# A change to a kernel

A Trainium2 kernel in Tile. Each change is traced through the code before it is run; then its result is given, and at the end why.

## The inputs

From the reference program:

~~~python
D_MODEL = 1024
BATCH = 1
SEQ = 1024
DEPTH = 1
N_META = 16
CHUNK = 128
RET_HEADS = 4
RET_DK = 128
RET_DV = 128
DSA_HEADS = 8
DSA_DH = 64
IDX_HEADS = 8
IDX_DH = 64
TOPK_MAX = 256
D_FF = 4 * D_MODEL
N_BUCKETS = 32
MAX_DISTANCE = 128
ROPE_BASE = 10000.0
EPS = 1e-6
NEG = -1e30
RET_W = RET_HEADS * RET_DV
DSA_W = DSA_HEADS * DSA_DH
D_MIX = RET_W + DSA_W
COL_SIZES = (RET_HEADS * RET_DK, RET_HEADS * RET_DK, RET_W, RET_W,
             DSA_W, DSA_DH, DSA_DH, IDX_HEADS * IDX_DH, IDX_DH, IDX_HEADS)
D_IN = sum(COL_SIZES)
SPLIT_POINTS = tuple(int(v) for v in np.cumsum(COL_SIZES)[:-1])
kernel_name = "hymba_retention_dsa_hybrid"
_drawn_inputs = setup_inputs
def setup_inputs(seed: int = 0) -> dict:
    key = jax.random.key(seed)
    ks = jax.random.split(key, 12)
    f32 = jnp.float32
    nrm = lambda k, s: jax.random.normal(k, s, dtype=f32)
    return {
        "x": nrm(ks[0], (BATCH, SEQ, D_MODEL)),
        "meta_tokens": nrm(ks[1], (N_META, D_MODEL)),
        "norm1_w": 1.0 + 0.02 * nrm(ks[2], (DEPTH, D_MODEL)),
        "w_in": nrm(ks[3], (DEPTH, D_MODEL, D_IN)) * D_MODEL ** -0.5,
        "ret_norm_w": 1.0 + 0.02 * nrm(ks[4], (DEPTH, RET_W)),
        "q_norm_w": 1.0 + 0.02 * nrm(ks[5], (DEPTH, DSA_DH)),
        "k_norm_w": 1.0 + 0.02 * nrm(ks[6], (DEPTH, DSA_DH)),
        "rel_bias": 0.5 * nrm(ks[7], (N_BUCKETS, DSA_HEADS)),
        "w_out": nrm(ks[8], (DEPTH, D_MIX, D_MODEL)) * D_MIX ** -0.5,
        "norm2_w": 1.0 + 0.02 * nrm(ks[9], (DEPTH, D_MODEL)),
        "w_ff1": nrm(ks[10], (DEPTH, D_MODEL, D_FF)) * D_MODEL ** -0.5,
        "w_ff2": nrm(ks[11], (DEPTH, D_FF, D_MODEL)) * D_FF ** -0.5,
    }
def setup_inputs(seed=0):
    import zlib
    import numpy as np
    out = dict(_drawn_inputs(seed))
    spreads = {}
    factors = {'norm1_w': 2.797, 'ret_norm_w': 6.895, 'q_norm_w': 8.0, 'k_norm_w': 8.0, 'norm2_w': 3.298}
    for name, (base, spread) in spreads.items():
        noise = np.random.default_rng([zlib.crc32(name.encode()), seed]).standard_normal(out[name].shape)
        drawn = base * np.exp(spread * noise) if base else spread * noise
        out[name] = __import__('jax').numpy.asarray(drawn.astype(out[name].dtype))
    for name, factor in factors.items():
        out[name] = (out[name] * factor).astype(out[name].dtype)
    return out
~~~

## The kernel

This version passes the check below. Parts that the changes do not touch are left out, as marked.

~~~python
from contextlib import ExitStack
import numpy as np
import concourse.bass as bass
import concourse.tile as tile
from concourse import mybir
from concourse._compat import with_exitstack
F32 = mybir.dt.float32
F32R = mybir.dt.float32r
BF = mybir.dt.bfloat16
I32 = mybir.dt.int32
AF = mybir.ActivationFunctionType
ALU = mybir.AluOpType
PSUM = bass.MemoryType.PSUM
DRAM = bass.MemoryType.DRAM
D = 1024
T = 1024
NM = 16
NB = 8
NK = NM + T
FF = 4096
NF = FF // 128
EPS = 1e-6
BIG = 1e30
TOPK = 256
RQ, RK, RV, RG, DQ, DK, DV, IQ, IK, IW = 0, 512, 1024, 1536, 2048, 2560, 2624, 2688, 3200, 3264
WIN = 272
WB = 9
SCRATCH = 1024
def shape_constants():
# ... lines 30 to 48 left out
    gam = [float(np.exp(lg[h] * 128)) for h in range(4)]
    L = WIN + 127
# ... lines 51 to 54 left out
    hot = np.zeros((32, L), np.float32)
    hot[bucket, np.arange(L)] = -1.0
    hot[31] += 1.0
    ident = np.eye(128, dtype=np.float32)
    pack = np.concatenate([a.reshape(128, -1) for a in (cos, sin, dec, vec)], axis=1)
    return ident, np.ascontiguousarray(pack), hot, gam
def chunks(n, c0=0):
    k = -(-n // 512)
    out = []
    for j in range(k):
        a, b = (n * j // k) // 2 * 2, (n * (j + 1) // k) // 2 * 2
        out.append((c0 + a, b - a))
    return out
@with_exitstack
def layer(ctx, tc, x, meta, norm1_w, w_in, ret_w, q_w, k_w, rel, w_out, norm2_w, w1, w2,
          ident_d, pack_d, hot_d, out, gam, dbg=None):
    nc = tc.nc
    dbg = dbg or (lambda name, ap: None)
    const = ctx.enter_context(tc.tile_pool(name="const", bufs=1))
    wp = ctx.enter_context(tc.tile_pool(name="wp", bufs=1))
    small = ctx.enter_context(tc.tile_pool(name="small", bufs=2))
    keep = ExitStack()
    kp_ = keep.enter_context(tc.tile_pool(name="keep", bufs=1, side="right"))
    stage = ExitStack()
    big = stage.enter_context(tc.tile_pool(name="p1", bufs=1))
    pp = ctx.enter_context(tc.tile_pool(name="pp", bufs=2, space=PSUM))
    dr = ctx.enter_context(tc.tile_pool(name="dr", bufs=1, space=DRAM))
    def psA():
        return pp.tile([128, 512], F32, tag="A", name="psA", bufs=3)
    def psB():
        return pp.tile([128, 512], F32, tag="R", name="psB", bufs=5)
    psC = psD = psB
    def page(name):
        return big.tile([128, 4, 512], F32R, tag="pg", name=name, bufs=8)
    nbuf = {"row": 3, "jk": 2}
    def row(name):
        return big.tile([128, NK], F32, tag="row", name=name, bufs=nbuf["row"])
    jk = {}
    def junk():
        return jk["act"]
    def junk_v():
        return jk["dve"]
    def bcast(src, n):
        return bass.AP(tensor=src.tensor, offset=src.offset, ap=[[0, 128], [1, n]])
    ident = const.tile([128, 128], F32, name="ident")
    nc.sync.dma_start(ident, ident_d)
    nrow = const.tile([128, D], F32, name="nrow", tag="nrow")
    nc.sync.dma_start(nrow, bcast(norm1_w, D))
    nhalf = const.tile([128, 9], F32, name="nhalf")
    nc.vector.memset(nhalf, -0.5)
    epst = {}
    for f in (1.0, 4.0, 64.0):
        epst[f] = const.tile([128, 9], F32, name=f"eps{int(f)}")
        nc.vector.memset(epst[f], EPS * f)
    def rsqrt(ms, k, f=1.0, P=128):
        y = small.tile([128, k], F32, name="rs_y", tag=f"rsy{k}", bufs=6)
        nc.gpsimd.tensor_tensor(y[:P], ms, epst[f][:P, :k], op=ALU.add)
        nc.gpsimd.tensor_tensor(y[:P], y[:P], nhalf[:P, :k], op=ALU.pow)
        return y
    def norm_T(src, P, dst):
        ss = small.tile([128, 1], F32, name="ss")
        nc.scalar.activation(junk()[:P, :D], src, AF.Square, scale=D ** -0.5, accum_out=ss[:P])
        r = rsqrt(ss[:P], 1, 1.0, P)
        u = row("u")
        nc.vector.scalar_tensor_tensor(u[:P, :D], src, r[:P], nrow[:P], op0=ALU.mult, op1=ALU.mult)
        for dg in range(2):
            tp = psB().rearrange("p (a b) -> p a b", a=4)
            for a in range(4):
                d = 4 * dg + a
                nc.tensor.transpose(tp[:, a, :P], u[:P, 128 * d:128 * d + 128], ident[:P, :P])
            hi, lo = dst(dg)
            nc.scalar.activation(hi, tp[:, :, :P], AF.Copy)
            nc.vector.tensor_tensor(lo, tp[:, :, :P], hi.bitcast(F32), op=ALU.subtract)
    ikh = big.tile([128, NK], F32R, name="ikh")
    ikl = big.tile([128, NK], F32R, name="ikl")
    iqt = [big.tile([128, 8, 128], F32R, name=f"iq{k}") for k in range(2)]
    for e in ("act", "dve", "top"):
        jk[e] = big.tile([128, NK], BF, name=f"jk_{e}")
    uth = [[page(f"uh{t}{g}") for g in range(2)] for t in range(2)]
    utl = [[page(f"ul{t}{g}") for g in range(2)] for t in range(2)]
    umh = const.tile([128, 8, NM], F32R, name="umh")
    uml = const.tile([128, 8, NM], F32R, name="uml")
    def load_x(b):
        xt = row("xt")
        nc.sync.dma_start(xt[:, :D], x[128 * b:128 * b + 128, :])
        return xt
    def split(raw, n, eng=None):
        hi = wp.tile([128, n], F32R, tag="wh", name="wh", bufs=WB)
        lo = wp.tile([128, n], F32R, tag="wl", name="wl", bufs=WB)
        shp = hi if len(raw.shape) == 2 else hi.rearrange("p (a b) -> p a b", a=raw.shape[1])
        shl = lo if len(raw.shape) == 2 else lo.rearrange("p (a b) -> p a b", a=raw.shape[1])
        nc.scalar.activation(shp, raw, AF.Copy)
        (eng or nc.gpsimd).tensor_tensor(shl, raw, shp.bitcast(F32), op=ALU.subtract)
        return hi, lo
    def load_cols(src, slices, d0=0, nd=8, eng=None):
        n = sum(w for _, w in slices)
        hs, ls = [], []
        for d in range(d0, d0 + nd, 2):
            raw = wp.tile([128, 2, n], F32, tag="wr", name="wr", bufs=3)
            w = slices[0][1]
            step = slices[1][0] - slices[0][0] if len(slices) > 1 else 0
            if len(slices) > 2:
                for j in range(2):
                    a = bass.AP(tensor=src.tensor, offset=src[128 * (d + j):, slices[0][0]:].offset,
                                ap=[[src.shape[1], 128], [step, len(slices)], [1, w]])
                    nc.sync.dma_start(raw[:, j].rearrange("p (s w) -> p s w", w=w), a)
            else:
                c = 0
                for s, w in slices:
                    nc.sync.dma_start(raw[:, :, c:c + w],
                                      src[128 * d:128 * d + 256, s:s + w].rearrange("(j p) w -> p j w", p=128))
                    c += w
            for j in range(2):
                h, l = split(raw[:, j], n, eng)
                hs.append(h)
                ls.append(l)
        return hs, ls
    def u_sl(b, d):
        if b == 8:
            return umh[:, d, :], uml[:, d, :]
        o = 128 * (b % 4)
        return uth[b // 4][d // 4][:, d % 4, o:o + 128], utl[b // 4][d // 4][:, d % 4, o:o + 128]
    def proj(ps, b, hs, ls, c0, n):
        P = NM if b == 8 else 128
        for d in range(8):
            uh, ul = u_sl(b, d)
            wh, wl = hs[d][:, c0:c0 + n], ls[d][:, c0:c0 + n]
            nc.tensor.matmul(ps[:P, :n], uh, wh, start=d == 0, stop=False)
            nc.tensor.matmul(ps[:P, :n], ul, wh, start=False, stop=False)
            nc.tensor.matmul(ps[:P, :n], uh, wl, start=False, stop=d == 7)
    def do_norm1(b):
        if b == 8:
            xm = row("xt")
            nc.sync.dma_start(xm[:NM, :D], meta)
            norm_T(xm[:NM, :D], NM, lambda g: (umh[:, 4 * g:4 * g + 4, :], uml[:, 4 * g:4 * g + 4, :]))
        else:
            o = 128 * (b % 4)
            xt = load_x(b)
            norm_T(xt[:, :D], 128, lambda g: (uth[b // 4][g][:, :, o:o + 128], utl[b // 4][g][:, :, o:o + 128]))
    NS = 200
    kn = kp_.tile([128, 9, 64], F32, name="kn")
    vv = kp_.tile([128, 9, 128], F32R, name="vv")
    absw = const.tile([128, NB, 8], F32, name="absw")
    sgnw = const.tile([128, NB, 8], F32, name="sgnw")
    w8 = const.tile([128, NB, 8], F32, name="w8")
    kss = const.tile([128, 9], F32, name="kss")
    nc.vector.memset(kss, 1.0)
    def small_proj(b, hs, ls):
        P = NM if b == 8 else 128
        ps = psA()
        proj(ps, b, hs, ls, 0, NS)
        s = big.tile([128, NS], F32, name="smp", tag="smp", bufs=3)
# ... lines 207 to 216 left out
        return s
    def stacks(tp, n, k0, hi, lo, sign):
        k = slice(k0, k0 + n)
        for a in (slice(0, 64), slice(64, 128)):
            nc.scalar.activation(hi[a, k], tp[0:64, :n], AF.Copy, scale=sign)
        for a in (slice(0, 64), slice(64, 128)):
            nc.vector.scalar_tensor_tensor(lo[a, k], tp[0:64, :n], sign, hi[0:64, k].bitcast(F32),
                                           op0=ALU.mult, op1=ALU.subtract)
    def key_T(srcs, k0, hi, lo, sign=1.0):
        tp = psB()
        n = 0
        for s, P in srcs:
            nc.tensor.transpose(tp[0:64, n:n + P], s, ident[:P, :P])
            n += P
        stacks(tp, n, k0, hi, lo, sign)
    ncol = [NM + 128 * (i + 1) for i in range(NB)]
    sc = [None] * NB
    def sc_tile(i, shape, dt, name):
        return kp_.tile(shape, dt, tag=f"sc{i}", name=name)
    def load_small():
        sh, sl = [], []
        lo8 = big.tile([128, 8, NS], F32R, tag="pk", name="wsl")
        for g in range(4):
            raw = wp.tile([128, 2, NS], F32, tag="wr", name="wrs", bufs=3)
            for c, w0, w in ((0, IK, 72), (72, DK, 128)):
                nc.sync.dma_start(raw[:, :, c:c + w], w_in[256 * g:256 * g + 256, w0:w0 + w].rearrange("(j p) w -> p j w", p=128))
            for j in range(2):
                hi = big.tile([128, NS], F32R, tag=("t1", "t2", "ro", "qkT")[g], name="wsh", bufs=2)
                lo = lo8[:, 2 * g + j]
                nc.scalar.activation(hi, raw[:, j], AF.Copy)
                nc.gpsimd.tensor_tensor(lo, raw[:, j], hi.bitcast(F32), op=ALU.subtract)
                sh.append(hi)
                sl.append(lo)
        return sh, sl
    def index_q(b):
        ps = psA()
        proj(ps, b, ih, il, 0, 512)
        nat = wp.tile([128, 512], F32, tag="rl", name="nat", bufs=2)
        nc.scalar.activation(nat, ps, AF.Copy, scale=0.125)
        tp = psB()
        for c in range(4):
            nc.tensor.transpose(tp[:, 128 * c:128 * c + 128], nat[:, 128 * c:128 * c + 128], ident)
        st = iqt[b % 2]
        t4 = tp.rearrange("p (c n) -> p c n", c=4)
        q4 = st.rearrange("p (c e) n -> p c e n", e=2)
        for e in range(2):
            a, z = (slice(0, 64), slice(64, 128)) if e == 0 else (slice(64, 128), slice(0, 64))
            nc.scalar.activation(q4[a, :, e], t4[a], AF.Copy)
            nc.vector.tensor_tensor(q4[z, :, e], t4[a], q4[a, :, e].bitcast(F32), op=ALU.subtract)
        return st
    def index(i, st):
        sc[i] = sc_tile(i, [128, ncol[i]], F32, "sc")
        for h in range(8):
            for c0, w in chunks(ncol[i]):
                dst = sc[i][:, c0:c0 + w]
                ps = psC()
                nc.tensor.matmul(ps[:, :w], st[:, h], ikh[:, c0:c0 + w], start=True, stop=False)
                nc.tensor.matmul(ps[:, :w], st[:, h], ikl[:, c0:c0 + w], start=False, stop=True)
                r = big.tile([128, 512], F32, tag="oh", name="rl", bufs=3)
                nc.scalar.activation(r[:, :w], ps[:, :w], AF.Relu, scale=absw[:, i, h:h + 1])
                if h == 0:
                    nc.vector.tensor_scalar(dst, r[:, :w], sgnw[:, i, h:h + 1], None, op0=ALU.mult)
                else:
                    nc.vector.scalar_tensor_tensor(dst, r[:, :w], sgnw[:, i, h:h + 1], dst, op0=ALU.mult, op1=ALU.add)
        diag = sc[i][:, ncol[i] - 128:]
        nc.gpsimd.affine_select(diag, diag, pattern=[[-1, 128]], compare_op=ALU.is_ge, fill=-BIG,
                                base=0, channel_multiplier=1)
    do_norm1(0)
    sh, sl = load_small()
    do_norm1(1)
    do_norm1(8)
    ih, il = load_cols(w_in, [(IQ, 512)])
    s8 = small_proj(8, sh, sl)
    key_T([(s8[:NM, 0:64], NM)], 0, ikh, ikl)
    for b in range(NB):
        if b + 2 < NB:
            do_norm1(b + 2)
        sb = small_proj(b, sh, sl)
        key_T([(sb[:, 0:64], 128)], NM + 128 * b, ikh, ikl)
        if b:
            index(b, index_q(b))
    sc[0] = sc_tile(0, [128, ncol[0]], F32, "sc")
    pk = big.tile([128, pack_d.shape[1]], F32, name="pk", tag="pk")
    nc.sync.dma_start(pk, pack_d)
    cosT = pk[:, 0:576].rearrange("p (b c) -> p b c", b=9)
    sinT = pk[:, 576:1152].rearrange("p (b c) -> p b c", b=9)
    decT = pk[:, 1152:1664].rearrange("p (h c) -> p h c", h=4)
    vecs = pk[:, 1664:1676].rearrange("p (k h) -> p k h", k=3)
    kgain = const.tile([128, 64], F32, name="kgain")
    nc.sync.dma_start(kgain, bcast(k_w, 64))
    qgain = const.tile([128, 64], F32, name="qgain")
    nc.sync.dma_start(qgain, bcast(q_w, 64))
    rgain = big.tile([128, 512], F32, name="rgain")
    nc.sync.dma_start(rgain, bcast(ret_w, 512))
    dbg("sc7", sc[7])
    yrd = dr.tile([128, NB, 512], F32, name="yrd")
    qd = dr.tile([128, NB, 512], F32, name="qd")
    def rotate(ps, P, b, nqk, name):
        src = ps[:P, 0:128 * nqk].rearrange("p (q s c) -> p q s c", q=nqk, s=2)
        t1 = big.tile([128, 2, 2, 64], F32, name="t1", tag="t1", bufs=2)
        t2 = big.tile([128, 2, 2, 64], F32, name="t2", tag="t2", bufs=2)
        nc.vector.tensor_tensor(t1[:P, :nqk], src, cosT[:P, b, None, None, :].to_broadcast([P, nqk, 2, 64]), op=ALU.mult)
        nc.vector.tensor_tensor(t2[:P, :nqk], src, sinT[:P, b, None, None, :].to_broadcast([P, nqk, 2, 64]), op=ALU.mult)
        ro = big.tile([128, 2, 2, 64], F32, name="ro", tag="ro", bufs=2)
        nc.gpsimd.tensor_tensor(ro[:P, :nqk, 0], t1[:P, :nqk, 0], t2[:P, :nqk, 1], op=ALU.subtract)
        nc.gpsimd.tensor_tensor(ro[:P, :nqk, 1], t1[:P, :nqk, 1], t2[:P, :nqk, 0], op=ALU.add)
        return ro.rearrange("p q s c -> p q (s c)")
    for h in range(4):
        hs, ls = load_cols(w_in, [(RQ + 128 * h, 128), (RK + 128 * h, 128), (RV + 128 * h, 128), (RG + 128 * h, 128)])
        ps = psA()
        proj(ps, 8, hs, ls, 128, 256)
        km = rotate(ps, NM, 8, 1, "km")
        vm = big.tile([128, 128], F32, name="vm", tag="vz", bufs=2)
        nc.scalar.activation(vm[:NM], ps[:NM, 128:256], AF.Copy, scale=vecs[:NM, 2, h:h + 1])
        pd = psD()
        nc.tensor.matmul(pd[:, 0:128], km[:NM, 0], vm[:NM], start=True, stop=True)
        S = big.tile([128, 128], F32, name="S", tag="S", bufs=2)
        nc.scalar.activation(S, pd[:, 0:128], AF.Copy)
        for t in range(2):
            ssr = small.tile([128, 4], F32, name="ssr")
            oh = big.tile([128, 4, 128], F32, name="oh", tag="oh", bufs=3)
            fg = big.tile([128, 4, 128], F32, name="fg", tag="fg", bufs=2)
            for q in range(4):
                c = 4 * t + q
                ps = psA()
                proj(ps, c, hs, ls, 0, 512)
                ro = rotate(ps, 128, c, 2, "ro")
                vz = big.tile([128, 128], F32, name="vz", tag="vz", bufs=2)
                nc.scalar.activation(vz, ps[:, 256:384], AF.Copy, scale=vecs[:, 1, h:h + 1])
                th = big.tile([128, 128], F32, name="th", tag="th", bufs=2)
                nc.scalar.activation(th, ps[:, 384:512], AF.Tanh, scale=0.5)
                gs = big.tile([128, 128], F32, name="gs", tag="gs", bufs=2)
                nc.vector.tensor_tensor(gs, ps[:, 384:512], rgain[:, 128 * h:128 * h + 128], op=ALU.mult)
                nc.vector.scalar_tensor_tensor(fg[:, q], th, 1.0, gs, op0=ALU.add, op1=ALU.mult)
                tp = psB()
                nc.tensor.transpose(tp[:, 0:128], ro[:, 0], ident)
                nc.tensor.transpose(tp[:, 128:256], ro[:, 1], ident)
                qkT = big.tile([128, 256], F32, name="qkT", tag="qkT", bufs=2)
                nc.scalar.activation(qkT, tp[:, 0:256], AF.Copy)
                p1 = psD()
                nc.tensor.matmul(p1[:, 0:128], qkT[:, 128:256], qkT[:, 0:128], start=True, stop=True)
                if c < 7:
                    nc.tensor.matmul(p1[:, 128:256], ro[:, 1], vz, start=True, stop=True)
                sm = big.tile([128, 128], F32, name="sm", tag="sm", bufs=2)
                nc.vector.tensor_tensor(sm, p1[:, 0:128], decT[:, h], op=ALU.mult)
                p2 = psD()
                nc.tensor.matmul(p2[:, 0:128], sm, vz, start=True, stop=False)
                nc.tensor.matmul(p2[:, 0:128], qkT[:, 0:128], S, start=False, stop=True)
                if c < 7:
                    Sn = big.tile([128, 128], F32, name="S", tag="S", bufs=2)
                    nc.vector.scalar_tensor_tensor(Sn, S, gam[h], p1[:, 128:256], op0=ALU.mult, op1=ALU.add)
                    S = Sn
                nc.scalar.activation(oh[:, q], p2[:, 0:128], AF.Copy, scale=vecs[:, 0, h:h + 1])
                nc.scalar.activation(junk()[:, :128], oh[:, q], AF.Square, scale=2.0 * 128.0 ** -0.5, accum_out=ssr[:, q:q + 1])
            r = rsqrt(ssr, 4, 4.0)
            for q in range(4):
                nc.vector.scalar_tensor_tensor(oh[:, q], oh[:, q], r[:, q:q + 1], fg[:, q], op0=ALU.mult, op1=ALU.mult)
            nc.sync.dma_start(yrd[:, 4 * t:4 * t + 4, 128 * h:128 * h + 128], oh)
            dbg(f"yr{h}{t}", oh.rearrange("p a b -> p (a b)"))
    hs, ls = load_cols(w_in, [(DQ, 512)])
    for b in range(NB):
        ps = psA()
        proj(ps, b, hs, ls, 0, 512)
        p3 = ps.rearrange("p (h c) -> p h c", h=8)
        sq = wp.tile([128, 8, 64], F32, tag="rl", name="sq", bufs=2)
        nc.scalar.activation(sq, p3, AF.Square)
        ssq = small.tile([128, 8], F32, name="ssq")
        nc.vector.tensor_reduce(ssq, sq, axis=mybir.AxisListType.X, op=ALU.add)
        r = rsqrt(ssq, 8, 64.0)
        qn = wp.tile([128, 8, 64], F32, tag="rl", name="qn", bufs=2)
        nc.vector.tensor_tensor(qn, p3, r[:, :, None].to_broadcast([128, 8, 64]), op=ALU.mult)
        nc.gpsimd.tensor_tensor(qn, qn, qgain[:, None, :].to_broadcast([128, 8, 64]), op=ALU.mult)
        nc.sync.dma_start(qd[:, b], qn.rearrange("p a b -> p (a b)"))
    def count_ge(g, cand, cnt):
        for j, i in enumerate(g):
            nc.vector.tensor_scalar(junk_v()[:, :ncol[i]], sc[i], cand[:, j:j + 1], 0.0, op0=ALU.is_ge, op1=ALU.add,
                                    accum_out=cnt[:, j:j + 1])
    def count_sign(g, cand, cnt):
        for j, i in enumerate(g):
            nc.scalar.activation(jk["top"][:, :ncol[i]], sc[i], AF.Sign, scale=-1.0, bias=cand[:, j:j + 1],
                                 accum_out=cnt[:, j:j + 1])
    def topk(g, on_act):
        k = len(g)
        def st(name, dt, bufs=2):
            return small.tile([128, k], dt, name=name, tag=f"{name}{g[0]}", bufs=bufs)
        zero = st("tz", F32, 1)
        nc.vector.memset(zero, 0.0)
        cnt = st("tcnt", F32)
        count_ge(g, zero, cnt)
        t0 = st("tt", I32)
# ... lines 407 to 441 left out
        for j, i in enumerate(g):
            n = ncol[i]
            Tj = thr[:, j:j + 1]
            need = small.tile([128, 1], F32, name="need")
            nc.vector.tensor_scalar(junk_v()[:, :n], sc[i], Tj, 0.0, op0=ALU.is_gt, op1=ALU.add, accum_out=need)
            nc.vector.tensor_scalar(need, need, -1.0, float(TOPK), op0=ALU.mult, op1=ALU.add)
            eq = big.tile([128, NK], BF, tag="eq", name="eq", bufs=1)
# ... lines 449 to 455 left out
            nc.gpsimd.affine_select(diag, diag, pattern=[[-1, 128]], compare_op=ALU.is_ge, fill=BIG,
                                    base=0, channel_multiplier=1)
    runs = [topk([6, 7], True), topk([1, 2, 3, 4, 5], False)]
    while runs:
        for g in list(runs):
            try:
                next(g)
            except StopIteration:
                runs.remove(g)
    nc.gpsimd.memset(sc[0], 0.0)
    nc.gpsimd.affine_select(sc[0][:, NM:], sc[0][:, NM:], pattern=[[-1, 128]], compare_op=ALU.is_ge, fill=BIG,
                            base=0, channel_multiplier=1)
    dbg("mk7", sc[7])
    dbg("mk1", sc[1])
    stage.close()
    up = ctx.enter_context(tc.tile_pool(name="up", bufs=1))
    knh = up.tile([128, NK], F32R, name="knh")
    knl = up.tile([128, NK], F32R, name="knl")
    bias = up.tile([128, 8, WIN], F32, name="bias")
    u2h = [[up.tile([128, 4, 512], F32R, name=f"vh0{g}") for g in range(2)], None]
    u2l = [[up.tile([128, 4, 512], F32R, name=f"vl0{g}") for g in range(2)], None]
    big = stage.enter_context(tc.tile_pool(name="p2", bufs=1))
    nbuf.update(row=8)
    jk["act"] = big.tile([128, D], BF, name="jk_act2")
    kr = rsqrt(kss, 9)
    for b in range(9):
        P = NM if b == 8 else 128
        nc.vector.scalar_tensor_tensor(kn[:P, b], kn[:P, b], kr[:P, b:b + 1], kgain[:P], op0=ALU.mult, op1=ALU.mult)
    key_T([(kn[:NM, 8], NM)], 0, knh, knl, -1.0)
    for t in range(2):
        key_T([(kn[:, b], 128) for b in range(4 * t, 4 * t + 4)], NM + 512 * t, knh, knl, -1.0)
    L = hot_d.shape[1]
    hot = big.tile([32, L], F32, tag="hp", name="hot", bufs=2)
    nc.sync.dma_start(hot, hot_d)
    relt = big.tile([32, 8], F32, name="relt")
    nc.sync.dma_start(relt, rel)
    gd = dr.tile([128, 8, L], F32, name="gd")
    for h in range(8):
        ps = psB()
        nc.tensor.matmul(ps[:, :L], relt[:, h:h + 1].to_broadcast([32, 128]), hot, start=True, stop=True)
        gt = row("gt")
        nc.scalar.activation(gt[:, :L], ps[:, :L], AF.Copy)
        nc.sync.dma_start(gd[:, h], gt[:, :L])
    gap = gd[:]
    nc.sync.dma_start(bias, bass.AP(tensor=gap.tensor, offset=gap.offset + 127, ap=[[8 * L - 1, 128], [L, 8], [1, WIN]]))
    dbg("bias", bias.rearrange("p a b -> p (a b)"))
    ydsa = {}
    segs = {}
    for i in range(NB):
        n = ncol[i]
        win = min(n, WIN)
        segs[i] = [(c0, w, False) for c0, w in chunks(n - win)] + [(n - win, win, True)]
    qst = {}
    def load_q(i):
        qr = wp.tile([128, 512], F32, tag="rl", name="qr", bufs=2)
        nc.sync.dma_start(qr, qd[:, i])
        tp = psB()
        for c in range(4):
            nc.tensor.transpose(tp[:, 128 * c:128 * c + 128], qr[:, 128 * c:128 * c + 128], ident)
        qst[i] = big.tile([128, 8, 128], F32R, tag="qs", name="qs", bufs=2)
        t4 = tp.rearrange("p (c n) -> p c n", c=4)
        q4 = qst[i].rearrange("p (c e) n -> p c e n", e=2)
        for e in range(2):
            a, z = (slice(0, 64), slice(64, 128)) if e == 0 else (slice(64, 128), slice(0, 64))
            nc.scalar.activation(q4[a, :, e], t4[a], AF.Copy)
            nc.vector.tensor_tensor(q4[z, :, e], t4[a], q4[a, :, e].bitcast(F32), op=ALU.subtract)
    def attend_p(i, g):
        n = ncol[i]
        win = min(n, WIN)
        mb = big.tile([128, 4, WIN], F32, tag="mb", name="mb", bufs=2)
        nc.gpsimd.tensor_tensor(mb[:, :, :win], bias[:, 4 * g:4 * g + 4, WIN - win:],
                                sc[i][:, None, n - win:].to_broadcast([128, 4, win]), op=ALU.add)
        P = []
        sums = small.tile([128, 4], F32, name="sums")
        rs = small.tile([128, 4], F32, name="rs")
        for hh in range(4):
            p = row("P")
            mn = small.tile([128, len(segs[i])], F32, name="mn", tag=f"mn{len(segs[i])}")
            for k, (c0, w, last) in enumerate(segs[i]):
                ps = psC()
                nc.tensor.matmul(ps[:, :w], qst[i][:, 4 * g + hh, :], knh[:, c0:c0 + w], start=True, stop=False)
                nc.tensor.matmul(ps[:, :w], qst[i][:, 4 * g + hh, :], knl[:, c0:c0 + w], start=False, stop=True)
                nc.vector.tensor_tensor_reduce(
                    out=p[:, c0:c0 + w], in0=ps[:, :w], in1=mb[:, hh, :win] if last else sc[i][:, c0:c0 + w],
                    scale=1.0, scalar=3e38, op0=ALU.add, op1=ALU.min, accum_out=mn[:, k:k + 1])
            m1 = mn
            if len(segs[i]) > 1:
                m1 = small.tile([128, 1], F32, name="m1")
                nc.vector.tensor_reduce(m1, mn, axis=mybir.AxisListType.X, op=ALU.min)
            nc.scalar.activation(p[:, :n], p[:, :n], AF.Exp, scale=-1.0, bias=m1, accum_out=sums[:, hh:hh + 1])
            nc.vector.reciprocal(rs[:, hh:hh + 1], sums[:, hh:hh + 1])
            nc.gpsimd.tensor_tensor(p[:, :n], p[:, :n], rs[:, hh:hh + 1].to_broadcast([128, n]), op=ALU.mult)
            P.append(p)
        return P
    def attend_v(i, g, P):
        if g == 0:
            ydsa[i] = big.tile([128, 4, 128], F32, tag="yd", name="yd", bufs=4)
        y = ydsa[i]
        pv = psD()
        tiles = [(8, 0, NM)] + [(b, NM + 128 * b, 128) for b in range(i + 1)]
        for k, (b, k0, kp) in enumerate(tiles):
            tp = psB()
            for hh in range(4):
                nc.tensor.transpose(tp[:kp, 128 * hh:128 * hh + 128], P[hh][:, k0:k0 + kp], ident)
            ph = big.tile([128, 512], F32R, tag="ph", name="ph", bufs=2)
            pl = big.tile([128, 512], F32R, tag="pl", name="pl", bufs=2)
            nc.scalar.activation(ph[:kp], tp[:kp], AF.Copy)
            nc.vector.tensor_tensor(pl[:kp], tp[:kp], ph[:kp].bitcast(F32), op=ALU.subtract)
            nc.tensor.matmul(pv, vv[:kp, b, :], ph[:kp], start=k == 0, stop=False)
            nc.tensor.matmul(pv, vv[:kp, b, :], pl[:kp], start=False, stop=k == len(tiles) - 1)
        p4 = pv.rearrange("p (c e n) -> p c e n", c=2, e=2)
        tmp = small.tile([128, 2, 128], F32, name="ytmp", tag="ytmp", bufs=2)
        for e in range(2):
            a, z = (slice(0, 64), slice(64, 128)) if e == 0 else (slice(64, 128), slice(0, 64))
            nc.scalar.activation(tmp[a], p4[z, :, e], AF.Copy)
            nc.vector.tensor_tensor(y[a, 2 * g:2 * g + 2], p4[a, :, e], tmp[a], op=ALU.add)
        if g == 1:
            dbg(f"yd{i}", y.rearrange("p a b -> p (a b)"))
    nrow = const.tile([128, D], F32, name="nrow2", tag="nrow")
    nc.sync.dma_start(nrow, bcast(norm2_w, D))
    hd = dr.tile([128, NB, D], F32, name="hd")
    ow = {}
    def out_piece(t, ch, b):
        if b == 4 * t:
            ow[0] = load_cols(w_out, [(512 * ch, 512)])
        hs, ls = ow[0]
        yr = wp.tile([128, 512], F32, tag="rl", name="yr", bufs=2)
        nc.sync.dma_start(yr, yrd[:, b])
        hp = big.tile([128, 512], F32, tag="hp", name="hp", bufs=2)
        nc.sync.dma_start(hp, x[128 * b:128 * b + 128, 512 * ch:512 * ch + 512])
        tp = psB()
        for c in range(4):
            nc.tensor.transpose(tp[:, 128 * c:128 * c + 128], yr[:, 128 * c:128 * c + 128], ident)
        ps = psA()
        for k, src in enumerate((tp.rearrange("p (c n) -> p c n", c=4), ydsa[b])):
            yh = big.tile([128, 4, 128], F32R, tag="yh", name="yh", bufs=3)
            yl = big.tile([128, 4, 128], F32R, tag="yl", name="yl", bufs=3)
            nc.scalar.activation(yh, src, AF.Copy)
            nc.vector.tensor_tensor(yl, src, yh.bitcast(F32), op=ALU.subtract)
            for c in range(4):
                d = 4 * k + c
                nc.tensor.matmul(ps, yh[:, c], hs[d], start=d == 0, stop=False)
                nc.tensor.matmul(ps, yl[:, c], hs[d], start=False, stop=False)
                nc.tensor.matmul(ps, yh[:, c], ls[d], start=False, stop=d == 7)
        nc.vector.tensor_tensor(hp, ps, hp, op=ALU.add)
        nc.sync.dma_start(hd[:, b, 512 * ch:512 * ch + 512], hp)
    def norm2_a(b):
        hr = row("hr")
        nc.sync.dma_start(hr[:, :D], hd[:, b])
        norm2(b, hr[:, :D])
    def norm2(b, src):
        s = slice(128 * (b % 4), 128 * (b % 4) + 128)
        norm_T(src, 128, lambda g: (u2h[b // 4][g][:, :, s], u2l[b // 4][g][:, :, s]))
    units = [(i, g) for i in range(NB) for g in range(2)]
    load_q(0)
    prev = None
    for i, g in units:
        if g == 0 and i + 1 < NB:
            load_q(i + 1)
        P = attend_p(i, g)
        if prev:
            attend_v(*prev)
        prev = (i, g, P)
        if i >= 4:
            k = 2 * (i - 4) + g
            out_piece(0, k // 4, k % 4)
    attend_v(*prev)
    for b in range(4):
        norm2_a(b)
# ... lines 625 to 628 left out
    big = ctx.enter_context(tc.tile_pool(name="p3", bufs=1))
    nbuf.update(row=2)
    hbuf = {k: [big.tile([128, T], F32R, name=f"{k}{j}") for j in range(4)] for k in ("hh", "hl")}
    hcnt = [0]
    u2h[1] = [big.tile([128, 4, 512], F32R, name=f"vh1{g}") for g in range(2)]
    u2l[1] = [big.tile([128, 4, 512], F32R, name=f"vl1{g}") for g in range(2)]
    acc = big.tile([128, NB, D], F32, name="acc")
    jk["act"] = big.tile([128, D], BF, name="jk_act3")
    for b in range(NB):
        nc.sync.dma_start(acc[:, b], hd[:, b])
        dbg(f"h{b}", acc[:, b])
        if b >= 4:
            norm2(b, acc[:, b])
    G = 2
    def ff1(g):
        res = []
        hl = {}
        for dg in range(2):
            raw = wp.tile([128, 4, 128 * G], F32, tag="wr", name="wr1", bufs=3)
# ... lines 648 to 650 left out
        for f in range(G):
            hh, hl_ = hbuf["hh"][hcnt[0] % 4], hbuf["hl"][hcnt[0] % 4]
            hcnt[0] += 1
            for t in range(2):
# ... lines 655 to 663 left out
                r = wp.tile([128, 512], F32, tag="rl", name="rf", bufs=2)
                nc.scalar.activation(r, ps, AF.Relu)
                sq = big.tile([128, 512], F32, tag="sqf", name="sqf", bufs=2)
# ... lines 667 to 671 left out
    def ff2(g, hid):
        ws = []
        for f in range(G):
            raw = wp.tile([128, D], F32, tag="wr", name="wr2", bufs=3)
# ... lines 676 to 697 left out
_INS = ["x", "meta_tokens", "norm1_w", "w_in", "ret_norm_w", "q_norm_w", "k_norm_w", "rel_bias", "w_out",
        "norm2_w", "w_ff1", "w_ff2"]
def build(nc, inputs, dbg=None):
    arrays, args = {}, []
    def add(name, a):
        arrays[name] = a
        args.append(nc.dram_tensor(name, a.shape, mybir.dt.from_np(a.dtype), kind="ExternalInput").ap())
# ... lines 705 to 709 left out
    ident, pack, hot, gam = shape_constants()
# ... lines 711 to 713 left out
    args.append(nc.dram_tensor("out_0_dram", (T, D), F32, kind="ExternalOutput").ap())
# ... lines 715 to 717 left out
def kernel(**inputs):
    import concourse.bacc as _bacc
    from concourse.bass_utils import run_bass_kernel_spmd as _run
    nc = _bacc.Bacc("TRN2", target_bir_lowering=False, num_devices=1, dynamic_dma_scratch_size=SCRATCH)
    arrays = build(nc, inputs)
    r = _run(nc, [arrays], core_ids=[0])
    return r.results[0]["out_0_dram"].reshape(1, T, D)
~~~

## The check

Each version is built for the chip and then run in the instruction-level simulator with its race detector on. The run must end, and the outputs must be finite and agree with the reference within bounds. A version can fail by a data race, a semaphore race, a deadlock, NaN or inf, wrong values, a read of memory that it has not written, or a refusal by the build. The simulator fills memory that was never written with NaN and refuses most reads of bytes that still belong to an earlier tile. Tile gives a tile its slot at its first write; tiles of one tag take their slots in the order in which the code first writes them, while other ready work may be reordered; a deadlock over slots is found when the kernel is built. The race detector takes semaphore waits and drains, with what follows from them, as order. Queue order serves between TensorE's matmuls and transposes, except in the row-tile case below; on another engine it does not order a compute instruction's write after an earlier compute instruction's read, whatever the distance. It also counts as data races, when nothing orders them, two engines on one PSUM bank and 32-partition quadrant, reads included; two matmuls from different row tiles of one tiling mode into one bank and quadrant; and two Pool instructions in which different Q7 cores both read or both write the same 16 partitions, the cores being counted from each operand's start partition. A wait on an engine's compute instruction covers its earlier compute instructions. Most reads of SBUF or PSUM bytes last written under another tensor's name are refused, padding included.

## Change 1, to the kernel above

~~~diff
--- before.py
+++ after.py
@@ -127,15 +127,19 @@
             nc.vector.tensor_tensor(lo, tp[:, :, :P], hi.bitcast(F32), op=ALU.subtract)
     ikh = big.tile([128, NK], F32R, name="ikh")
     ikl = big.tile([128, NK], F32R, name="ikl")
-    iqt = [big.tile([128, 8, 128], F32R, name=f"iq{k}") for k in range(2)]
+    xin = {}
+    for b in (1, 2):
+        xin[b] = big.tile([128, D], F32, tag="iq", name="xt", bufs=2)
+    uth = [[page(f"uh{t}{g}") for g in range(2)] for t in range(2)]
+    utl = [[page(f"ul{t}{g}") for g in range(2)] for t in range(2)]
     for e in ("act", "dve", "top"):
         jk[e] = big.tile([128, NK], BF, name=f"jk_{e}")
-    uth = [[page(f"uh{t}{g}") for g in range(2)] for t in range(2)]
-    utl = [[page(f"ul{t}{g}") for g in range(2)] for t in range(2)]
     umh = const.tile([128, 8, NM], F32R, name="umh")
     uml = const.tile([128, 8, NM], F32R, name="uml")
     def load_x(b):
-        xt = row("xt")
+        xt = xin.get(b)
+        if xt is None:
+            xt = row("xt")
         nc.sync.dma_start(xt[:, :D], x[128 * b:128 * b + 128, :])
         return xt
     def split(raw, n, eng=None):
@@ -256,7 +260,7 @@
         tp = psB()
         for c in range(4):
             nc.tensor.transpose(tp[:, 128 * c:128 * c + 128], nat[:, 128 * c:128 * c + 128], ident)
-        st = iqt[b % 2]
+        st = big.tile([128, 8, 128], F32R, tag="iq", name="iq", bufs=2)
         t4 = tp.rearrange("p (c n) -> p c n", c=4)
         q4 = st.rearrange("p (c e) n -> p c e n", e=2)
         for e in range(2):
@@ -282,6 +286,18 @@
         nc.gpsimd.affine_select(diag, diag, pattern=[[-1, 128]], compare_op=ALU.is_ge, fill=-BIG,
                                 base=0, channel_multiplier=1)
     do_norm1(0)
+    L = hot_d.shape[1]
+    hot = wp.tile([32, L], F32, tag="rl", name="hot", bufs=2)
+    nc.sync.dma_start(hot, hot_d)
+    relt = const.tile([32, 8], F32, name="relt")
+    nc.sync.dma_start(relt, rel)
+    gd = dr.tile([128, 8, L], F32, name="gd")
+    for h in range(8):
+        ps = psB()
+        nc.tensor.matmul(ps[:, :L], relt[:, h:h + 1].to_broadcast([32, 128]), hot, start=True, stop=True)
+        gt = wp.tile([128, 512], F32, tag="rl", name="gt", bufs=2)
+        nc.scalar.activation(gt[:, :L], ps[:, :L], AF.Copy)
+        nc.sync.dma_start(gd[:, h], gt[:, :L])
     sh, sl = load_small()
     do_norm1(1)
     do_norm1(8)
@@ -321,8 +337,9 @@
         nc.gpsimd.tensor_tensor(ro[:P, :nqk, 0], t1[:P, :nqk, 0], t2[:P, :nqk, 1], op=ALU.subtract)
         nc.gpsimd.tensor_tensor(ro[:P, :nqk, 1], t1[:P, :nqk, 1], t2[:P, :nqk, 0], op=ALU.add)
         return ro.rearrange("p q s c -> p q (s c)")
-    for h in range(4):
-        hs, ls = load_cols(w_in, [(RQ + 128 * h, 128), (RK + 128 * h, 128), (RV + 128 * h, 128), (RG + 128 * h, 128)])
+    st = {}
+    def ret_meta(h):
+        hs, ls = st["w", h]
         ps = psA()
         proj(ps, 8, hs, ls, 128, 256)
         km = rotate(ps, NM, 8, 1, "km")
@@ -332,47 +349,64 @@
         nc.tensor.matmul(pd[:, 0:128], km[:NM, 0], vm[:NM], start=True, stop=True)
         S = big.tile([128, 128], F32, name="S", tag="S", bufs=2)
         nc.scalar.activation(S, pd[:, 0:128], AF.Copy)
-        for t in range(2):
-            ssr = small.tile([128, 4], F32, name="ssr")
-            oh = big.tile([128, 4, 128], F32, name="oh", tag="oh", bufs=3)
-            fg = big.tile([128, 4, 128], F32, name="fg", tag="fg", bufs=2)
-            for q in range(4):
-                c = 4 * t + q
-                ps = psA()
-                proj(ps, c, hs, ls, 0, 512)
-                ro = rotate(ps, 128, c, 2, "ro")
-                vz = big.tile([128, 128], F32, name="vz", tag="vz", bufs=2)
-                nc.scalar.activation(vz, ps[:, 256:384], AF.Copy, scale=vecs[:, 1, h:h + 1])
-                th = big.tile([128, 128], F32, name="th", tag="th", bufs=2)
-                nc.scalar.activation(th, ps[:, 384:512], AF.Tanh, scale=0.5)
-                gs = big.tile([128, 128], F32, name="gs", tag="gs", bufs=2)
-                nc.vector.tensor_tensor(gs, ps[:, 384:512], rgain[:, 128 * h:128 * h + 128], op=ALU.mult)
-                nc.vector.scalar_tensor_tensor(fg[:, q], th, 1.0, gs, op0=ALU.add, op1=ALU.mult)
-                tp = psB()
-                nc.tensor.transpose(tp[:, 0:128], ro[:, 0], ident)
-                nc.tensor.transpose(tp[:, 128:256], ro[:, 1], ident)
-                qkT = big.tile([128, 256], F32, name="qkT", tag="qkT", bufs=2)
-                nc.scalar.activation(qkT, tp[:, 0:256], AF.Copy)
-                p1 = psD()
-                nc.tensor.matmul(p1[:, 0:128], qkT[:, 128:256], qkT[:, 0:128], start=True, stop=True)
-                if c < 7:
-                    nc.tensor.matmul(p1[:, 128:256], ro[:, 1], vz, start=True, stop=True)
-                sm = big.tile([128, 128], F32, name="sm", tag="sm", bufs=2)
-                nc.vector.tensor_tensor(sm, p1[:, 0:128], decT[:, h], op=ALU.mult)
-                p2 = psD()
-                nc.tensor.matmul(p2[:, 0:128], sm, vz, start=True, stop=False)
-                nc.tensor.matmul(p2[:, 0:128], qkT[:, 0:128], S, start=False, stop=True)
-                if c < 7:
-                    Sn = big.tile([128, 128], F32, name="S", tag="S", bufs=2)
-                    nc.vector.scalar_tensor_tensor(Sn, S, gam[h], p1[:, 128:256], op0=ALU.mult, op1=ALU.add)
-                    S = Sn
-                nc.scalar.activation(oh[:, q], p2[:, 0:128], AF.Copy, scale=vecs[:, 0, h:h + 1])
-                nc.scalar.activation(junk()[:, :128], oh[:, q], AF.Square, scale=2.0 * 128.0 ** -0.5, accum_out=ssr[:, q:q + 1])
+        st["S", h] = S
+    def ret_in(h, c):
+        hs, ls = st["w", h]
+        q = c % 4
+        if q == 0:
+            st["ss", h] = small.tile([128, 4], F32, name="ssr")
+            st["oh", h] = big.tile([128, 4, 128], F32, name="oh", tag="oh", bufs=3)
+            st["fg", h] = big.tile([128, 4, 128], F32, name="fg", tag="fg", bufs=2)
+        ps = psA()
+        proj(ps, c, hs, ls, 0, 512)
+        ro = rotate(ps, 128, c, 2, "ro")
+        vz = big.tile([128, 128], F32, name="vz", tag="vz", bufs=2)
+        nc.scalar.activation(vz, ps[:, 256:384], AF.Copy, scale=vecs[:, 1, h:h + 1])
+        th = big.tile([128, 128], F32, name="th", tag="th", bufs=2)
+        nc.scalar.activation(th, ps[:, 384:512], AF.Tanh, scale=0.5)
+        gs = big.tile([128, 128], F32, name="gs", tag="gs", bufs=2)
+        nc.vector.tensor_tensor(gs, ps[:, 384:512], rgain[:, 128 * h:128 * h + 128], op=ALU.mult)
+        nc.vector.scalar_tensor_tensor(st["fg", h][:, q], th, 1.0, gs, op0=ALU.add, op1=ALU.mult)
+        return h, c, ro, vz, st["ss", h], st["oh", h], st["fg", h]
+    def ret_out(h, c, ro, vz, ssr, oh, fg):
+        q = c % 4
+        S = st["S", h]
+        tp = psB()
+        nc.tensor.transpose(tp[:, 0:128], ro[:, 0], ident)
+        nc.tensor.transpose(tp[:, 128:256], ro[:, 1], ident)
+        qkT = big.tile([128, 256], F32, name="qkT", tag="qkT", bufs=2)
+        nc.scalar.activation(qkT, tp[:, 0:256], AF.Copy)
+        p1 = psD()
+        nc.tensor.matmul(p1[:, 0:128], qkT[:, 128:256], qkT[:, 0:128], start=True, stop=True)
+        if c < 7:
+            nc.tensor.matmul(p1[:, 128:256], ro[:, 1], vz, start=True, stop=True)
+        sm = big.tile([128, 128], F32, name="sm", tag="sm", bufs=2)
+        nc.vector.tensor_tensor(sm, p1[:, 0:128], decT[:, h], op=ALU.mult)
+        p2 = psD()
+        nc.tensor.matmul(p2[:, 0:128], qkT[:, 0:128], S, start=True, stop=False)
+        nc.tensor.matmul(p2[:, 0:128], sm, vz, start=False, stop=True)
+        if c < 7:
+            Sn = big.tile([128, 128], F32, name="S", tag="S", bufs=2)
+            nc.vector.scalar_tensor_tensor(Sn, S, gam[h], p1[:, 128:256], op0=ALU.mult, op1=ALU.add)
+            st["S", h] = Sn
+        nc.scalar.activation(oh[:, q], p2[:, 0:128], AF.Copy, scale=vecs[:, 0, h:h + 1])
+        nc.scalar.activation(junk()[:, :128], oh[:, q], AF.Square, scale=2.0 * 128.0 ** -0.5, accum_out=ssr[:, q:q + 1])
+        if q == 3:
             r = rsqrt(ssr, 4, 4.0)
-            for q in range(4):
-                nc.vector.scalar_tensor_tensor(oh[:, q], oh[:, q], r[:, q:q + 1], fg[:, q], op0=ALU.mult, op1=ALU.mult)
-            nc.sync.dma_start(yrd[:, 4 * t:4 * t + 4, 128 * h:128 * h + 128], oh)
-            dbg(f"yr{h}{t}", oh.rearrange("p a b -> p (a b)"))
+            for j in range(4):
+                nc.vector.scalar_tensor_tensor(oh[:, j], oh[:, j], r[:, j:j + 1], fg[:, j], op0=ALU.mult, op1=ALU.mult)
+            nc.sync.dma_start(yrd[:, c - 3:c + 1, 128 * h:128 * h + 128], oh)
+            dbg(f"yr{h}{c // 4}", oh.rearrange("p a b -> p (a b)"))
+    prev = None
+    for h in range(4):
+        st["w", h] = load_cols(w_in, [(o + 128 * h, 128) for o in (RQ, RK, RV, RG)])
+        ret_meta(h)
+        for c in range(NB):
+            cur = ret_in(h, c)
+            if prev:
+                ret_out(*prev)
+            prev = cur
+    ret_out(*prev)
     hs, ls = load_cols(w_in, [(DQ, 512)])
     for b in range(NB):
         ps = psA()
@@ -484,26 +518,15 @@
     key_T([(kn[:NM, 8], NM)], 0, knh, knl, -1.0)
     for t in range(2):
         key_T([(kn[:, b], 128) for b in range(4 * t, 4 * t + 4)], NM + 512 * t, knh, knl, -1.0)
-    L = hot_d.shape[1]
-    hot = big.tile([32, L], F32, tag="hp", name="hot", bufs=2)
-    nc.sync.dma_start(hot, hot_d)
-    relt = big.tile([32, 8], F32, name="relt")
-    nc.sync.dma_start(relt, rel)
-    gd = dr.tile([128, 8, L], F32, name="gd")
-    for h in range(8):
-        ps = psB()
-        nc.tensor.matmul(ps[:, :L], relt[:, h:h + 1].to_broadcast([32, 128]), hot, start=True, stop=True)
-        gt = row("gt")
-        nc.scalar.activation(gt[:, :L], ps[:, :L], AF.Copy)
-        nc.sync.dma_start(gd[:, h], gt[:, :L])
     gap = gd[:]
     nc.sync.dma_start(bias, bass.AP(tensor=gap.tensor, offset=gap.offset + 127, ap=[[8 * L - 1, 128], [L, 8], [1, WIN]]))
     dbg("bias", bias.rearrange("p a b -> p (a b)"))
     ydsa = {}
     segs = {}
+    wins = {i: min(ncol[i], WIN if i < 2 else 240) for i in range(NB)}
     for i in range(NB):
         n = ncol[i]
-        win = min(n, WIN)
+        win = wins[i]
         segs[i] = [(c0, w, False) for c0, w in chunks(n - win)] + [(n - win, win, True)]
     qst = {}
     def load_q(i):
@@ -521,7 +544,7 @@
             nc.vector.tensor_tensor(q4[z, :, e], t4[a], q4[a, :, e].bitcast(F32), op=ALU.subtract)
     def attend_p(i, g):
         n = ncol[i]
-        win = min(n, WIN)
+        win = wins[i]
         mb = big.tile([128, 4, WIN], F32, tag="mb", name="mb", bufs=2)
         nc.gpsimd.tensor_tensor(mb[:, :, :win], bias[:, 4 * g:4 * g + 4, WIN - win:],
                                 sc[i][:, None, n - win:].to_broadcast([128, 4, win]), op=ALU.add)
@@ -543,11 +566,10 @@
                 m1 = small.tile([128, 1], F32, name="m1")
                 nc.vector.tensor_reduce(m1, mn, axis=mybir.AxisListType.X, op=ALU.min)
             nc.scalar.activation(p[:, :n], p[:, :n], AF.Exp, scale=-1.0, bias=m1, accum_out=sums[:, hh:hh + 1])
-            nc.vector.reciprocal(rs[:, hh:hh + 1], sums[:, hh:hh + 1])
-            nc.gpsimd.tensor_tensor(p[:, :n], p[:, :n], rs[:, hh:hh + 1].to_broadcast([128, n]), op=ALU.mult)
             P.append(p)
-        return P
-    def attend_v(i, g, P):
+        nc.vector.reciprocal(rs, sums)
+        return P, rs
+    def attend_v(i, g, P, rs):
         if g == 0:
             ydsa[i] = big.tile([128, 4, 128], F32, tag="yd", name="yd", bufs=4)
         y = ydsa[i]
@@ -563,12 +585,17 @@
             nc.vector.tensor_tensor(pl[:kp], tp[:kp], ph[:kp].bitcast(F32), op=ALU.subtract)
             nc.tensor.matmul(pv, vv[:kp, b, :], ph[:kp], start=k == 0, stop=False)
             nc.tensor.matmul(pv, vv[:kp, b, :], pl[:kp], start=False, stop=k == len(tiles) - 1)
+        rb = psB()
+        for hh in range(4):
+            nc.tensor.transpose(rb[:, 128 * hh:128 * hh + 128], rs[:, hh:hh + 1].to_broadcast([128, 128]), ident)
+        r4 = rb.rearrange("p (c e n) -> p c e n", c=2, e=2)
         p4 = pv.rearrange("p (c e n) -> p c e n", c=2, e=2)
         tmp = small.tile([128, 2, 128], F32, name="ytmp", tag="ytmp", bufs=2)
         for e in range(2):
             a, z = (slice(0, 64), slice(64, 128)) if e == 0 else (slice(64, 128), slice(0, 64))
             nc.scalar.activation(tmp[a], p4[z, :, e], AF.Copy)
-            nc.vector.tensor_tensor(y[a, 2 * g:2 * g + 2], p4[a, :, e], tmp[a], op=ALU.add)
+            nc.vector.tensor_tensor(tmp[a], p4[a, :, e], tmp[a], op=ALU.add)
+            nc.vector.tensor_tensor(y[a, 2 * g:2 * g + 2], r4[a, :, e], tmp[a], op=ALU.mult)
         if g == 1:
             dbg(f"yd{i}", y.rearrange("p a b -> p (a b)"))
     nrow = const.tile([128, D], F32, name="nrow2", tag="nrow")
@@ -612,10 +639,10 @@
     for i, g in units:
         if g == 0 and i + 1 < NB:
             load_q(i + 1)
-        P = attend_p(i, g)
+        P, rs = attend_p(i, g)
         if prev:
             attend_v(*prev)
-        prev = (i, g, P)
+        prev = (i, g, P, rs)
         if i >= 4:
             k = 2 * (i - 4) + g
             out_piece(0, k // 4, k % 4)
~~~

### Trace

**Step 1. The diff, hunk by hunk.**
- `iqt` (two fixed tiles) goes. `xin[1]`, `xin[2]` take tag "iq", bufs=2, 4096 B each. The `jk` and page allocations swap order.
- `load_x` uses `xin` for blocks 1 and 2.
- `index_q` takes `st` from tag "iq".
- The bias table (`hot`, `relt`, `gd`, `gt`) moves to just after `do_norm1(0)`. `hot` and `gt` use wp tag "rl" (bufs=2), `relt` goes to const.
- The retention loop is split into `ret_meta`, `ret_in`, `ret_out`, skewed by one chunk. The `p2` matmuls swap order.
- The bias window becomes 240 for i >= 2.
- Softmax division moves after P·V: `rs` is returned, transposed into `rb`, multiplied into `y`.

**Step 2. Tag "iq".** First writes in code order: `xin[1]` in `do_norm1(1)`, `xin[2]` in `do_norm1(2)` at b=0, `iq` for b=1, then b=2 and so on. Does the third tile find a slot? `xin[1]` is last read by `norm_T`'s `scalar_tensor_tensor`, which precedes `index_q(1)`, so it can be released. `iq` for b=3 needs `iq` for b=1, whose last readers are in `index(1, ...)`, called before. All 4096 B are rewritten: `q4[a, :, e]` and `q4[z, :, e]` for e=0,1 cover both halves of all eight heads. No stale bytes are read.

**Step 3. Tag "rl" in the bias build.** L = 272+127 = 399, so `hot` is 1596 B and `gt` 2048 B. `hot` holds one slot until matmul h=7, so the `gt` tiles share the other. Can this lock? gt0 is freed when its store to `gd` completes, gt1 takes that slot, and so on. Nothing a `gt` waits for needs `hot` freed first, since slots come from the free pool. PSUM: matmul 5 needs the R slot of matmul 0, freed by gt0's ACT copy. The chain moves on; afterwards `nat` reuses both slots. The matmul reads `hot[32, L]` and `relt[32, 8]`, both written in full by DMA.

**Step 4. `gd` to `bias`.** The stores to `gd` now come long before the read through `gap`. The read and `gd[:]` are unchanged, and the same tile handle carries the dependency. `L` is still the layer's variable. Ordered.

**Step 5. Names.** `st = {}` at layer level: `index_q` assigns its own local `st`, `index` takes it as a parameter, and `topk` defines a local function `st`. None collides. `prev` is reset by `prev = None` before the attention loop.

**Step 6. Retention skew, first trips.** h=0: `ret_meta` writes km (ro), vm (vz), S. `ret_in(0,0)` takes the second ro and vz. `ret_in(0,1)` takes those of km and vm, free after the `pd` matmul. `ret_out(0,0)` frees ro0 and vz0, then `ret_in(0,2)` takes them. Two live at most.

**Step 7. Middle trip, c=4.** `ret_in(0,4)` replaces the dictionary entries for ss, oh and fg before `ret_out(0,3)` runs. Does `ret_out` get the new ones? No: `prev` carries the old tiles in its tuple. fg then has two live tiles in two slots. oh and ssr are first written in `ret_out`, so only after the earlier group has been issued.

**Step 8. Head change.** After h=0, c=7, (0,7) is pending. `load_cols` for h=1 needs eight wh slots of nine; the old ones are last read in `proj(7)`, already issued, and `ret_out` reads no weights. `ret_meta(1)` takes ro and vz beside ro7 and vz7: two live. S: the state for (0,7) was written in `ret_out(0,6)`, which also made its predecessor's last read; the new head's S takes that slot. `ret_out(0,7)` reads `st["S", 0]`, and `ret_out(1,0)` then finds the old slot free. fg of group (0,t=0) was released at c=4, so `ret_in(1,0)` finds a slot. The last `ret_out(*prev)` precedes the DQ projection.

**Step 9. `p2`.** The S product opens with start=True and `sm @ vz` accumulates into the same 128 columns. One group in one bank, so the sum is unchanged.

**Step 10. Window 240.** Outside it the code adds no bias. Row 0 is at n-128, and the nearest key outside is n-241, distance 113. Is bucket 31 already reached? The bucket lines are left out; with 32 causal buckets and maximum distance 128 the last begins at 16·8^(15/16), about 112.4, so 113 is the first integer inside. The table row is `hot[31]` minus the bucket, thus 0 there. The slice `WIN - win:` = 32: keeps the right-aligned 240 columns: `bias[p, c]` is table index 127-p+c = 271-d. For i=1, n=272, win=272, chunks(0) is empty. For i=7, 800 gives two of 400; for i=5, 544 gives two of 272. Every width is even and below 512.

**Step 11. Late normalisation.** `exp` of (minimum minus value) is at most 1 and each sum at least 1, so `reciprocal(rs, sums)` is finite; all four columns of `sums` are written by then. The transpose gives rb[j, 128·hh+q] = rs[q, hh], which matches `pv`'s columns 128·hh+q, and both use the same "(c e n)" view. Values agree.

**Step 12. Operands and slots there.** The `to_broadcast([128,128])` data operand is a step-0 free pattern, the form the `relt` matmul also uses. Each VectorE instruction has one PSUM input: p4 with tmp, then r4 with tmp. The Trainium skill's PSUM page allows at most one. `rs` and `sums` have two slots: rs(u) and rs(u+1) are live, and rs(u+2) is written after `attend_v(u)`. Row "P" needs 4+4 = 8 of 8, as P(u) is released in `attend_v(u)`.

**Step 13. Banks.** ACT reads p4[z] while VectorE reads p4[a]: could these collide in `pv`? Both belong to one tile, and accesses by two engines to one bank are serialised. For e=0 VectorE also waits for `tmp[a]`. `rb` is read only by VectorE after its transposes.

**Step 14. Space.** "iq" equals the old `iqt`, 8192 B. "rl" keeps 2048 B slots. The only growth is `relt`, 32 B per partition in const. The printed p1-stage tags sum to about 222 KiB against 223 KiB left after SCRATCH, but some of `topk`'s small tags are left out, so the exact total cannot be formed.

**Step 15. Forecast.** No fault follows from the printed lines. The riskiest access is the key at distance 113, just outside the window; `WIN if i < 2 else 240` leaves it in bucket 31, where the table is zero. Residual risk is the 32 B in a nearly full SBUF. The version is expected to pass.

Verdict before the run: it passes the check (chance of passing: 84 in 100).

### Result

The version deadlocked.

~~~text
DeadlockException: Deadlock detected!
Tile yd_6028 (needed by I-6104, InstTensorTensor from kernel.py::598) is waiting for a slot of tag 'yd' (without tag= or offset=, a tile's tag is its name) of pool 'p2' (bufs=4); all of that tag's slots are held by yd_5072, yd_5221, yd_5440, yd_5681.
Tile ytmp_6517 (needed by I-6518, InstActivation from kernel.py::596) is waiting for a slot of tag 'ytmp' (without tag= or offset=, a tile's tag is its name) of pool 'small' (bufs=2); all of that tag's slots are held by ytmp_6101, ytmp_6309.
Tile yr_7220 (needed by I-7221, InstDMACopy from kernel.py::610) is waiting for a slot of tag 'rl' of pool 'wp' (bufs=2); all of that tag's slots are held by yr_6783, yr_7002.
Tile wh_7704 (needed by I-7706, InstActivation from kernel.py::150) is waiting for a slot of tag 'wh' (without tag= or offset=, a tile's tag is its name) of pool 'wp' (bufs=9); all of that tag's slots are held by wh_6745, wh_6749, wh_6755, wh_6759, wh_6765, wh_6769, wh_6775, wh_6779, wh_7700.
Tile hp_7222 (needed by I-7223, InstDMACopy from kernel.py::612) is waiting for a slot of tag 'hp' (without tag= or offset=, a tile's tag is its name) of pool 'p2' (bufs=2); all of that tag's slots are held by hp_6785, hp_7004.
Tile wr_7728 (needed by I-7729, InstDMACopy from kernel.py::168) is waiting for a slot of tag 'wr' (without tag= or offset=, a tile's tag is its name) of pool 'wp' (bufs=3); all of that tag's slots are held by wr_7698, wr_7708, wr_7718.
Tile mb_7264 (needed by I-7265, InstTensorTensor from kernel.py::549) is waiting for a slot of tag 'mb' (without tag= or offset=, a tile's tag is its name) of pool 'p2' (bufs=2); all of that tag's slots are held by mb_6827, mb_7046.
Tile psB_6665 (needed by I-6666, InstMatmult from kernel.py::581) is waiting for a slot of tag 'R' of pool 'pp' (bufs=5); all of that tag's slots are held by psB_6096, psB_6304, psB_6434, psB_6512, psB_6653.
[cut]
~~~

## Trying a fix

The cut message shows `yd_6028`, `ydsa[4]`, waiting at line 598 while blocks 0 to 3 hold all four 'yd' slots. `ydsa[0]` is last read by `out_piece(0, 1, 0)` in unit (6, 0), after `attend_v(5, 1)`. The change made the write of `y` read `rb`, so stalled units (4, 0) and (4, 1) keep `psB_6096` and `psB_6304` besides both 'ytmp' slots. Unit (5, 0), stuck at `ytmp_6517`, holds `pv` 6434 and `rb` 6512; `pv` 6653 of (5, 1) takes the fifth 'R' slot. Transpose tile `psB_6665` finds none, so `out_piece` cannot free `ydsa[0]`. The repair must finish every PSUM read before waiting for 'yd': multiply into `tmp`, then copy to `y`. A fifth 'yd' buffer would cost 2048 B in a nearly full SBUF.

~~~diff
--- before.py
+++ after.py
@@ -596,5 +596,6 @@
             nc.scalar.activation(tmp[a], p4[z, :, e], AF.Copy)
             nc.vector.tensor_tensor(tmp[a], p4[a, :, e], tmp[a], op=ALU.add)
-            nc.vector.tensor_tensor(y[a, 2 * g:2 * g + 2], r4[a, :, e], tmp[a], op=ALU.mult)
+            nc.vector.tensor_tensor(tmp[a], r4[a, :, e], tmp[a], op=ALU.mult)
+            nc.vector.tensor_copy(y[a, 2 * g:2 * g + 2], tmp[a])
         if g == 1:
             dbg(f"yd{i}", y.rearrange("p a b -> p (a b)"))
~~~

Units (4, 0) and (4, 1) now stall holding only `tmp`. Units (5, 0) and (5, 1) hold `pv` and `rb` each, four of five 'R' slots, so one slot carries the transposes and `out_piece(0, 1, 0)`, which frees `ydsa[0]`. The kernel before the change also held four, by four `pv` tiles. No space is added and values are unchanged. The margin of one slot, and faults that the build's deadlock hid, remain risks. Chance of passing: 83 in 100.

The patched version passed the check.

The run bears out the cause as far as the build goes; the patched version was not run on a chip. The patch cures the fault and keeps the late normalisation, at the price of one more VectorE copy per pass of the loop over `e`, each writing a quarter of `y`. "must finish every PSUM read" is too strong: by the count, a fifth 'yd' buffer would also let block 4 release its `rb` tiles, space permitting.

## Why change 1 failed

The deciding rule is the stated check's: tiles of one tag are first written in code order, so the later `tp` of `out_piece` cannot pass an earlier tile of the tag that still lacks a slot. Before the change the same wait for `yd` existed, but each stalled unit kept one PSUM tile, its `pv`, and the one slot left over was enough to reach the releasing read.

On a chip. The build stops while the instructions are being ordered, so no program exists and nothing reaches a chip.

The trace in hindsight. No step visited tag `yd`. Step 12 counted `rs` and row "P", and step 13 considered `rb` only for bank conflicts; neither counted how long `rb` holds one of the five R slots. Step 15's "No fault follows from the printed lines" was therefore false: the printed `out_piece(0, k // 4, k % 4)` with k = 2·(i−4)+g, set beside `bufs=4` and the unit in which `ydsa[4]` is first written (i=4, g=1, which calls `attend_v` for (4, 0)), gives the length of this wait, and the printed five R slots and two 'ytmp' slots then give the deadlock. Its naming of the 32 B as the residual risk and its expectation of a pass fell with it. The patched version keeps the wait for `yd` but takes the `rb` tiles of block 4 out of it; those of block 5 still wait for it, through 'ytmp'.

To carry over. When a reader of one tile also writes a tile that waits for a slot, directly or through a third tag, the first tile keeps its own slot for that long. Find the last read that frees the awaited slot, and count the holders of the first tile's tag until that read is reached in code order.
